# A change to a kernel

A Trainium2 kernel in raw Bass. Each change is traced through the code before it is run; then its result is given, and at the end why.

## The inputs

From the reference program:

~~~python
D_MODEL = 1024
BATCH = 1
SEQ = 512
DEPTH = 1
CHUNK = 64
QBLK = 128
N_MIXERS = 4
N_MEM = 256
ATT_HEADS = 16
ATT_HD = D_MODEL // ATT_HEADS
ML_HEADS = 4
ML_DK = D_MODEL // 2 // ML_HEADS
ML_DV = D_MODEL // ML_HEADS
GLA_HEADS = 4
GLA_DK = D_MODEL // 2 // GLA_HEADS
GLA_DV = D_MODEL // GLA_HEADS
GLA_RANK = 16
GLA_TAU = 16.0
XA_HEADS = 4
XA_HD = D_MODEL // XA_HEADS
D_FF = 2816
CONV_W = 3
DN_ALPHA = (2.0 * DEPTH) ** 0.25
DN_BETA = (8.0 * DEPTH) ** -0.25
LN_EPS = 1e-5
RMS_EPS = 1e-6
FOX_F_BIAS = 2.0
ML_F_BIAS = 3.0
SB_IN = 3 * D_MODEL
FOX_IN = 3 * D_MODEL + ATT_HEADS
ML_WIDTHS = [ML_HEADS * ML_DK, ML_HEADS * ML_DK, ML_HEADS * ML_DV, ML_HEADS * ML_DV, ML_HEADS, ML_HEADS]
GLA_WIDTHS = [GLA_HEADS * GLA_DK, GLA_HEADS * GLA_DK, GLA_HEADS * GLA_DV, GLA_HEADS * GLA_DV, GLA_RANK]
F32 = jnp.float32
HEAD_A = 64
N_HEADS_A = 8
C_A = N_HEADS_A * HEAD_A
R_DECAY = 64
R_ICLR = 64
R_VRES = 32
GN_EPS = HEAD_A * 1e-5
C_B = 512
C_C = 512
N_POOL_GROUPS = 4
def setup_inputs(seed=0):
    out = dict(first_inputs(seed))
    for name, value in second_inputs(seed + 1).items():
        if name != "x":
            out[name + "_2"] = value
    return out
def setup_inputs(seed=0):
    import zlib
    import numpy as np
    out = dict(_drawn_inputs(seed))
    spreads = {}
    factors = {'ffn_conv_b': 4.148,
     'rwkv_w_up_2': 28.766,
     'rwkv_a0_2': 4.333,
     'rwkv_k_k_2': 13.595,
     'rwkv_gn_b_2': 7.606,
     'rwkv_k_a_2': 2.693}
    for name, (base, spread) in spreads.items():
        noise = np.random.default_rng([zlib.crc32(name.encode()), seed]).standard_normal(out[name].shape)
        drawn = base * np.exp(spread * noise) if base else spread * noise
        out[name] = __import__('jax').numpy.asarray(drawn.astype(out[name].dtype))
    for name, factor in factors.items():
        out[name] = (out[name] * factor).astype(out[name].dtype)
    return out
~~~

## The kernel

This version passes the check below. Parts that the changes do not touch are left out, as marked.

~~~python
import numpy as np
from contextlib import ExitStack
import concourse.bass as bass
from concourse import mybir
F32 = mybir.dt.float32
F32R = mybir.dt.float32r
ALU = mybir.AluOpType
ACT = mybir.ActivationFunctionType
P = 128
SEQ = 512
MEM = 256
D = 1024
# ... lines 13 to 15 left out
XA_HEADS = 4
D_FF = 2816
FFB = D_FF // P
NS = SEQ // P
CA = 4
# ... lines 21 to 64 left out
CONST_WIDTHS = [("ident", P), ("mean", P), ("heads", P), ("suffix", P), ("all", P), ("never", P), ("strict", P),
# ... lines 66 to 80 left out
def build_block(nc, w, xT, memT, vec, const, small, pool_count, outT):
    ctx = ExitStack()
    with ctx:
# ... lines 84 to 175 left out
        rw_t = at("rw_t", [P, CA, SEQ], A0 + 68)
        lora = at("lora", [P, SEQ], A0 + 84)
        rw_ld = at("rw_ld", [P, CA, SEQ], 80)
        rw_n = at("rw_n", [P, CA, SEQ], 88)
        omm = at("omm", [P, 17], A0 + 88.5)
        rw_b = at("rw_b", [P, CA, SEQ], A0 + 90)
        cen = at("cen", [P, CA, NS], A0 + 88.75)
        oka = at("oka", [P, CA], A0 + 89.5)
        tiny = at("tiny", [P, 1], A0 + 89.75)
# ... lines 185 to 226 left out
        ps = ctx.enter_context(nc.psum_tensor("ps", [P, 8, 512], F32))
# ... lines 228 to 234 left out
        def C(name, n=P):
            return con[:, C0[name]:C0[name] + n]
        def V(name, j=0):
            return vcol[:, bass.ds(V0[name] + j, 1)]
        ident = C("ident")
# ... lines 240 to 251 left out
        XO_MEAN, XO_VAR = [6, 4], [7, 5]
# ... lines 253 to 258 left out
        HALF = [slice(0, SEQ // 2), slice(SEQ // 2, SEQ)]
        def xo_cols(n):
            half = XO_PARTS[n][1]
            return slice(0, SEQ) if half is None else HALF[half]
# ... lines 263 to 301 left out
        NORMS = {"wo": 0, "xo": 1, "down": 2}
# ... lines 303 to 348 left out
        rw_kk_s = sem("rw_kk")
# ... lines 350 to 353 left out
        rw_ss_mm_s = sem("rw_ss_mm")
        rw_sqrt_s = sem("rw_sqrt")
        rw_lc_s = sem("rw_lc")
        rw_e_s = sem("rw_e")
        rw_barg_s = sem("rw_barg")
        rw_bmm_s = sem("rw_bmm")
        rw_bonus_s = sem("rw_bonus")
        rw_bcopy_s = sem("rw_bcopy")
# ... lines 362 to 494 left out
        def _(pe):
# ... lines 496 to 681 left out
            def wo_sums():
                for n, (made, key, src) in enumerate(((acc_made, "acc_made", "acc"), (acc2_made, "acc2_made", "acc2"))):
                    pe.wait_ge(made, KB + BEFORE[key]["wo"])
                    pe.matmul(ps[:, 2 + n, :], C("mean"), norm_tile("wo", src)[:], start=True, stop=True).then_inc(sums_done, 1)
# ... lines 686 to 719 left out
            def half_sums(half):
                o = ps[:, SUM_BANK[half], HALF[0]]
                pe.wait_ge(acc2_made, KB + BEFORE["acc2_made"]["out"])
                pe.matmul(o, C("mean"), acc2[:, HALF[half]], start=True, stop=False)
                pe.wait_ge(sq_made, KB + half + BEFORE["sq_made"]["out"])
                pe.matmul(o, C("mean"), sqv[:, (KB - 1) % 2, HALF[half]], start=False, stop=True).then_inc(sums_done, 1)
# ... lines 726 to 765 left out
            def xa_values(h):
# ... lines 767 to 770 left out
                for d in range(2):
                    cols = slice((2 * h + d) * P, (2 * h + d + 1) * P)
# ... lines 773 to 793 left out
            def xo_sums(half, parts=range(2)):
                for n in parts:
                    made, src, bank = ((acc_made, acc, XO_MEAN[half]), (acc2_made, acc2, XO_VAR[half]))[n]
                    pe.wait_ge(made, BEFORE["acc_made" if n == 0 else "acc2_made"]["xo"] + 8 + 2 * half)
                    pe.matmul(ps[:, bank, HALF[half]], C("mean"), src[:, HALF[half]], start=True, stop=True).then_inc(sums_done, 1)
# ... lines 799 to 870 left out
                for c in range(DOWN_UNITS):
                    product(ps[:, bank, :], u + c, (u + c) % RING,
                            lambda k: f_hi[:, 8 * c + k, :], lambda k: f_lo[:, 8 * c + k, :],
                            (lambda k: (ff_made, 8 * c + k + 3)) if first else None,
                            blocks=min(8, FFB - 8 * c), k0=8 * c, last_k=FFB - 1,
                            between=between if c == DOWN_UNITS - 1 else None)
            pe.wait_ge(ff_conv, UP_BANKS + 2 * FFB - 3)
            down_tile(0, U0["down"], 0, first=True)
            pe.wait_ge(ff_conv, UP_BANKS + 2 * FFB)
            pe.wait_ge(evac, EV0["down"] + CREDIT)
            down_tile(1, U0["down"] + DOWN_UNITS, 1)
            for t in range(2, KB - 1):
                pe.wait_ge(y_made, t + (BEFORE["y_made"]["down"] + CREDIT - 1))
                down_tile(t, U0["down"] + DOWN_UNITS * t, t % 2)
            def joint_sums():
                for n, (at_n, src) in enumerate(((MU, acc), (VAR, acc2), (GB, acc5), (GY, acc4), (ROOT2, acc3))):
                    pe.wait_ge(acc_made, acc_done(KB - 1, (0, 2, 1, 3, 4)[n]))
                    pe.matmul(joint_place(0, at_n), C("mean"), src[:, HALF[0]], start=True, stop=True).then_inc(sums_done, 1)
            def joint_early():
                for at_n, src in ((MU, acc), (VAR, acc2), (GB, acc5), (GY, acc4), (ROOT2, acc3)):
                    pe.matmul(joint_place(1, at_n), C("mean"), src[:, HALF[1]], start=at_n in (MU, GB, GY), stop=False,
                              skip_group_check=True)
            def joint_late(src, table):
                for at_n, m in table:
                    pe.matmul(joint_place(1, at_n), m, src, start=False, stop=True, skip_group_check=True).then_inc(sums_done, 1)
            def joint_y_sums():
                pe.wait_ge(y_made, BEFORE["y_made"]["down"] + CREDIT + KB + 1)
                joint_late(Y[:, KB - 1, HALF[1]], ((MU, C("mean")), (GB, mean_g[:, 2, :]), (GY, mean_g[:, 1, :])))
            def joint_square_sums():
                pe.wait_ge(sq_made, BEFORE["sq_made"]["down"] + KB + 1)
                joint_late(sqv[:, (KB - 1) % 2, HALF[1]], ((VAR, C("mean")), (ROOT2, mean_g[:, 0, :])))
            def down_half(half):
                for c in range(DOWN_UNITS):
                    u = U0["down"] + DOWN_UNITS * (KB - 1) + c
                    for k in range(min(8, FFB - 8 * c)):
                        if not half and k % 4 == 0:
                            pe.wait_ge(wlo_made, 2 * u + 1 + k // 4)
                        if half and (c, k) == (0, 7):
                            joint_sums()
                        kk = 8 * c + k
                        wh, wl = unit_hi(u)[:, k * P:(k + 1) * P], unit_lo(u)[:, k * P:(k + 1) * P]
                        o = ps[:, DOWN_BANK[half], HALF[half]]
                        pe.matmul(o, wl, f_hi[:, kk, HALF[half]], start=(kk == 0), stop=False)
                        pe.matmul(o, wh, f_lo[:, kk, HALF[half]], start=False, stop=False)
                        mm = pe.matmul(o, wh, f_hi[:, kk, HALF[half]], start=False, stop=(kk == FFB - 1))
                    if half:
                        mm.then_inc(unit_done, 1)
                if not half:
                    mm.then_inc(half_tile_s, 1)
            pe.wait_ge(acc_made, BEFORE["acc_made"]["down"] + 1)
            pe.matmul(ps[:, 2, 0:3 * KB], C("mean"), gcol[:, 0:3, :].rearrange("p a n -> p (a n)"), start=True, stop=True).then_inc(sums_done, 1)
            down_half(0)
            pe.wait_ge(y_made, KB - 2 + (BEFORE["y_made"]["down"] + CREDIT))
            down_half(1)
            def shifted(t0, n):
                for t in range(t0, t0 + n):
                    b, bank = U0["rwkv"] + t, SHIFT_BANK[t]
                    before = [x for x in range(t) if SHIFT_BANK[x] == bank]
                    if before:
                        pe.wait_ge(rw_shifted_s, before[-1] + 1)
                    product(ps[:, bank, :], b, None, x_rows, x_rows_lo)
            FIRST = [(0, 0), (0, 1), (0, 2), (1, 0), (1, 1), (1, 2)] + [(n, k) for k in range(3, KB) for n in range(2)] +                 [(n, k) for n in range(2, 5) for k in range(KB)]
            SECOND = [(n, k) for k in range(4) for n in range(5)] + [(n, k) for n in range(5) for k in range(4, KB)]
            pe.wait_ge(evac, EV0["rwkv"] + CREDIT)
            pe.wait_ge(y_made, BEFORE["y_made"]["down"] + CREDIT + KB)
            joint_early()
            halves(U0["rwkv"], SHIFT_BANK, "pre", 0, FIRST, {FIRST.index((0, 1)): joint_y_sums,
                                 FIRST.index((1, 0)): joint_square_sums,
                                 FIRST.index((2, 0)): lambda: pe.wait_ge(centred, BEFORE["centred"]["down"] + KB),
                                 FIRST.index((3, 0)): lambda: pe.wait_ge(normed, BEFORE["normed"]["down"] + KB),
                                 FIRST.index((4, 0)): lambda: pe.wait_ge(x_scaled, KB)})
            halves(U0["rwkv"], SHIFT_BANK, "pre", 1, SECOND, {})
            pe.wait_ge(small_in_s, 16)
            pe.wait_ge(rw_tanh_s, 1)
            for part in range(2):
                for j in range(CA):
                    if part:
                        pe.wait_ge(rw_sig_s, j + 1)
                    pe.matmul(ps[:, 4 + j, :], w_small[64 * part:64 * part + 64, 0, j * P:(j + 1) * P],
# ... lines 950 to 964 stand in the diff
                return tile[rows, j, c * CH:(c + 1) * CH]
            def half(d):
                return slice(HB * d, HB * d + HB)
            def chunk_scores(c, q, bank, n):
                for h in heads_of(q):
                    rows = half(h % 2)
                    o = ps[:, bank + h % 4, :].rearrange("p (a n m) -> p a n m", a=2, n=2)[:, :, n, :]
                    mm = pe.matmul(o, chunk((rw_a, rw_k)[n], h // 2, c, rows),
                                   rw_rkk[rows, h // 2::2 * CA, c * CH:(c + 1) * CH],
                                   start=True, stop=True, skip_group_check=True)
                if n:
                    mm.then_inc(ch_scored_s, 1)
            def later_scores(c, q):
                if q == 0:
                    pe.wait_ge(ch_tok_s, 3 * c)
                    if c >= 2:
                        pe.wait_ge(ch_y_s, c - 1)
                        pe.wait_ge(ch_s_s, c - 1)
                else:
                    pe.wait_ge(ch_d_s, 4 * c + 2)
                    pe.wait_ge(ch_m_s, 2 * c + 1)
                chunk_scores(c, q, 4, 0)
            def turned_x(c, g):
                pe.wait_ge(ch_t0_s, 2 * c + g + 1)
                if c:
                    pe.wait_ge(ch_rb_s, 2 * (NL * c - 1) + g + 1)
                    pe.wait_ge(ch_xt_s, 2 * (NL * c - 1) + g + 1)
                for h in range(4):
                    for d in range(2):
                        mm = pe.matmul(ps[half(1 - d), g, h * HB:(h + 1) * HB], XT[half(d), c % 2, g, 1, h, :],
                                       levels[half(d), len(LEVELS), :], start=True, stop=True)
                mm.then_inc(ch_x0mm_s, 1)
            def turn(c):
                if not c:
                    pe.wait_ge(ch_d_s, 4)
                    pe.wait_ge(ch_m_s, 2)
                for n, tile in enumerate((rw_a, rw_k, rw_v)):
                    if c >= 2 and n == 1:
                        pe.wait_ge(ch_y_s, c)
                    if c and n == 2:
                        pe.wait_ge(ch_s_s, c)
                    for j in range(CA):
                        mm = pe.transpose(ps[:, (6, 7, 4)[n], j * P:(j + 1) * P], chunk(tile, j, c), ident)
                    mm.then_inc(ch_turned_s, 1)
            def placed(c, h, bank):
                if c and h >= 4:
                    return ps[half(1 - h % 2), 7, (h // 2 - 2) * P:(h // 2 - 1) * P]
                return ps[half(h % 2), bank, (h // 2) * P:(h // 2 + 1) * P]
            def right_side(c):
                pe.wait_ge(ch_mask_s, 2 * c + 2)
                pe.wait_ge(ch_tok_s, 3 * c + 3)
                if c:
                    pe.wait_ge(ch_s_s, c)
                    for h in (0, 1, 4, 5, 2, 3, 6, 7):
                        r = half(h % 2)
                        pe.matmul(placed(c, h, 6), St[r, h // 2, :], rw_rkk[r, 2 * CA + h // 2, c * CH:(c + 1) * CH],
                                  start=(h % 4 < 2), stop=False, skip_group_check=True)
                for h in range(8):
                    r = half(h % 2)
                    mm = pe.matmul(placed(c, h, 6), tok[:, 2, h // 2, r], M[c % 2][:, h, 2, :],
                                   start=(c == 0 and h < 2), stop=True, skip_group_check=True)
                mm.then_inc(ch_rmm_s, 1)
            def right_side_turned(c):
                pe.wait_ge(ch_rt_s, c + 1)
                for j in range(CA):
                    mm = pe.transpose(ps[:, 7, j * P:(j + 1) * P], sa[:, j * P:(j + 1) * P], ident)
                mm.then_inc(ch_rhmm_s, 1)
            def corner_first(c):
                if c < NS - 1:
                    pe.wait_ge(ch_d_s, 4 * c + 8)
                    pe.wait_ge(ch_m_s, 2 * c + 4)
                pe.wait_ge(ch_xt_s, 2 * NL * (c + 1))
                for n in range(4):
                    for g in range(2):
                        mm = pe.matmul(ps[half(1 - g), 4, n * HB:(n + 1) * HB], blk[HB:P, c % 2, 4 * g + n, HB:P],
                                       XT[HB:P, c % 2, g, 0, n, :], start=True, stop=True)
                mm.then_inc(ch_e1mm_s, 1)
            def corner(c):
                pe.wait_ge(ch_e1_s, c + 1)
# ... lines 1044 to 1118 left out
            def level(c, l):
# ... lines 1120 to 1135 left out
                for g in range(2):
# ... lines 1137 to 1143 left out
                    for h in range(4):
                        cols = slice((4 + h) * HB, (5 + h) * HB)
# ... lines 1146 to 1150 left out
            pe.wait_ge(rw_barg_s, CA + 1)
            pe.wait_ge(rw_bcopy_s, 1)
# ... lines 1153 to 1155 left out
            shifted(14, 1)
# ... lines 1157 to 1160 left out
            shifted(15, 1)
            for g in range(2):
                turned_x(0, g)
            shifted(16, 1)
# ... lines 1165 to 1198 left out
            def head_sums(hi, lo):
                for j in range(CA):
                    pe.matmul(ps[:, 4 + j, :], heads_r[:], lo[:, j, :], start=True, stop=False)
                    mm = pe.matmul(ps[:, 4 + j, :], heads_r[:], hi[:, j, :], start=False, stop=True)
                mm.then_inc(gn_mm_s, 1)
# ... lines 1204 to 1206 left out
            head_sums(y_hi, y_lo)
# ... lines 1208 to 1210 left out
            head_sums(sq_hi, sq_lo)
# ... lines 1212 to 1228 left out
            def seventh(out, wh, wl, hi, lo, start=False):
                for k in range(QB):
                    cols = slice(k * P, (k + 1) * P)
# ... lines 1232 to 1239 left out
            def gate_pair(p, b, i=0, first=False):
                left, right = (slice(0, UNIT // 2), slice(UNIT // 2, UNIT))
# ... lines 1242 to 1306 left out
        def _(act):
            act.preload_act_table_set("natural_log_exp_and_others")
            act.sem_inc(evac, CREDIT)
            def split_hi(b, i=0, step=0, parts=range(2)):
# ... lines 1311 to 1315 left out
                for part in parts:
                    cols = slice(part * UNIT // 2, (part + 1) * UNIT // 2)
# ... lines 1318 to 1328 left out
            act.activation(suffix[:], C("suffix"), ACT.Copy).then_inc(mask_made, 1)
            act.activation(every[:], C("all"), ACT.Copy).then_inc(mask_made, 1)
            act.activation(ident_r[:], ident, ACT.Copy).then_inc(mask_made, 1)
            act.activation(never[:, 0, :], C("never"), ACT.Copy).then_inc(mask_made, 1)
            act.activation(never[:, 1, :], C("never"), ACT.Copy).then_inc(mask_made, 1)
# ... lines 1334 to 1342 left out
            def pair(g):
                u, last = PAIR_UNIT[g], g == PAIRS - 1
                for h in range(2):
# ... lines 1346 to 1356 left out
                    act.activation(soft[h][:], soft[h][:], ACT.Ln, bias=1.0).then_inc(sb_ln, 1)
# ... lines 1358 to 1406 left out
            def statistics(n, both=True):
# ... lines 1408 to 1411 left out
                act.activation(norm_tile(n, "rstd")[:], norm_tile(n, "rstd")[:], ACT.Ln).then_inc(ln_made, 1)
# ... lines 1413 to 1416 left out
            def scale_shift(n):
                v = KB * NORMS[n]
                with act.Fori(0, KB) as k:
                    act.wait_ge(normed, k + 1 + BEFORE["normed"][n])
                    shift = V("ln_b", v + k)
                    act.activation(x_hi[:, k, :], Y[:, k, :], ACT.Identity, bias=shift).then_inc(xhi_made, 1)
                    act.activation(H[:, k, :], Y[:, k, :], ACT.Identity, bias=shift).then_inc(h_made, 1)
# ... lines 1424 to 1429 left out
            def xa_soft(h):
# ... lines 1431 to 1433 left out
                for t in range(NS):
                    act.activation(prob[:, h % 2, t, :], ps[:, 2 + t // 2, (t % 2) * MEM:(t % 2 + 1) * MEM], ACT.Exp,
                                   bias=soft_max[:, h, t:t + 1], scale=float(D // XA_HEADS) ** -0.5,
# ... lines 1437 to 1468 left out
            def xo_root(half):
                cols = HALF[half]
                act.wait_ge(var_made, half + 1 + BEFORE["var_made"]["xo"])
                act.activation(rstd[:, cols], rstd[:, cols], ACT.Ln).then_inc(ln_made, 1)
                act.wait_ge(ln_made, half + 1 + BEFORE["ln_made"]["xo"])
                act.activation(ps[:, XO_VAR[half], cols], rstd[:, cols], ACT.Exp, scale=-0.5).then_inc(rstd_made, 1)
            def xo_shift(half, k):
                cols, shift = HALF[half], V("ln_b", KB * NORMS["xo"] + k)
                act.wait_ge(normed, KB * half + k + 1 + BEFORE["normed"]["xo"])
                act.activation(x_hi[:, k, cols], Y[:, k, cols], ACT.Identity, bias=shift).then_inc(xhi_made, 1)
                act.activation(H[:, k, cols], Y[:, k, cols], ACT.Identity, bias=shift).then_inc(h_made, 1)
# ... lines 1480 to 1501 left out
            def ff_taken(t, i=0):
# ... lines 1503 to 1505 left out
                act.activation(conv[:, t % UP_BANKS, :], ps[:, t % UP_BANKS, :], ACT.Identity,
                               scale=V("ffn_conv", (4 + t % 2) * FFB + p),
                               bias=V("ffn_conv_b", (t % 2) * FFB + p)).then_inc(evac, 1)
# ... lines 1509 to 1539 left out
            for k in range(KB - 1):
                for c in range(DOWN_UNITS):
                    if c == DOWN_UNITS - 1:
                        down_square(k, slice(0, SEQ), k)
# ... lines 1544 to 1550 left out
            def joint_root(half, n, place):
                at_n = 2 * half + n + 1
                act.wait_ge(var_made, at_n + BEFORE["var_made"]["down"])
                act.activation(rstd[:, HALF[half]], rstd[:, HALF[half]], ACT.Ln).then_inc(ln_made, 1)
                act.wait_ge(ln_made, at_n + BEFORE["ln_made"]["down"])
                act.activation(joint_place(half, place), rstd[:, HALF[half]], ACT.Exp, scale=-0.5).then_inc(rstd_made, 1)
            def h_made_of(half, k):
                act.wait_ge(normed, KB * half + k + 1 + BEFORE["normed"]["down"])
                act.activation(H[:, k, HALF[half]], Y[:, k, HALF[half]], ACT.Identity,
                               bias=V("ln_b", KB * NORMS["down"] + k)).then_inc(h_made, 1)
            def x_hi_of(half, k):
                act.wait_ge(x_scaled, KB * half + k + 1)
                act.activation(x_hi[:, k, HALF[half]], Y[:, k, HALF[half]], ACT.Copy).then_inc(xhi_made, 1)
            split_hi(U0["rwkv"])
            joint_square(0)
            joint_mean_square(0)
            joint_root(0, 0, ROOT)
            h_made_of(0, 0)
            joint_root(0, 1, ROOT2)
            h_made_of(0, 1)
            for k in range(KB):
                x_hi_of(0, k)
                if k + 2 < KB:
                    h_made_of(0, k + 2)
                if k == 0:
                    joint_square(1)
                    act.dma_start(w_small[:], small.rearrange("p (a n) -> p a n", n=SEQ)).then_inc(small_in_s, 16)
                if k in (0, 1):
                    split_hi(U0["rwkv"] + 1, parts=[k])
                if k in (3, 4):
                    split_hi(U0["rwkv"] + 2, parts=[k - 3])
                if k == 5:
                    joint_mean_square(1)
                if k >= 6:
                    split_hi(U0["rwkv"] + k - 3)
            joint_root(1, 0, ROOT)
            h_made_of(1, 0)
            joint_root(1, 1, ROOT2)
            h_made_of(1, 1)
            for k in range(KB):
                x_hi_of(1, k)
                if k + 2 < KB:
                    h_made_of(1, k + 2)
                if k == 4:
                    split_hi(U0["rwkv"] + 5)
            def scaled(t):
                b = U0["rwkv"] + t
                dst = rw_rk[:, t - 1, :] if 1 <= t <= 8 else rw_vz[:, t - 9, :] if t else lora[:]
                act.wait_ge(unit_done, b + CREDIT + 1)
                act.activation(dst, ps[:, SHIFT_BANK[t], :], ACT.Identity, scale=omm[:, (t - 1) % 17:(t - 1) % 17 + 1]).then_inc(evac, 1)
            def shifted(t):
                split_hi(U0["rwkv"] + t + 2)
                scaled(t)
            act.wait_ge(rw_cols_s, 3)
            scaled(0)
            act.wait_ge(rw_shifted_s, 1)
            act.activation(lora[0:64, :], lora[0:64, :], ACT.Tanh).then_inc(rw_tanh_s, 1)
            for t in range(1, 5):
                scaled(t)
            for part, (dst, bias) in enumerate(((rw_ld, "w0"), (rw_a, "a0"))):
                if part:
                    split_hi(U0["rwkv"] + 6)
                for j in range(CA):
                    act.wait_ge(rw_lora_mm_s, 4 * part + j + 1)
                    act.activation(dst[:, j, :], ps[:, 4 + j, :], ACT.Sigmoid, bias=V(bias, j)).then_inc(rw_sig_s, 1)
            for j in range(CA):
                act.wait_ge(rw_sig_s, CA + j + 1)
                act.activation(rw_f[:, j, :], rw_a[:, j, :], ACT.Identity, bias=oka[:, j:j + 1],
                               scale=V("k_a", j)).then_inc(rw_f_s, 1)
            act.preload_act_table_set("natural_log_exp_and_others")
            shifted(5)
            shifted(6)
            act.wait_ge(rw_lc_s, 2)
            act.activation(rw_e[:], rw_L[:], ACT.Exp, scale=-DECAY).then_inc(rw_e_s, 1)
            act.wait_ge(rw_e_s, 1)
            act.activation(rw_L[:], rw_L[:], ACT.Exp, scale=DECAY).then_inc(rw_e_s, 1)
            def key_scaled(j):
                act.wait_ge(rw_shifted_s, 5 + j + 1)
                act.activation(rw_n[:, j, :], rw_k[:, j, :], ACT.Square, scale=V("k_k", j)).then_inc(rw_kk_s, 1)
                act.activation(rw_kk[:, j, :], rw_k[:, j, :], ACT.Identity, scale=V("k_k", j)).then_inc(rw_kk_s, 1)
            shifted(7)
            act.activation(rw_ld[:], rw_ld[:], ACT.Exp, scale=DECAY).then_inc(rw_e_s, 1)
            act.activation(gfac[:], gfac[:], ACT.Exp, scale=DECAY).then_inc(rw_e_s, 1)
            key_scaled(0)
            key_scaled(1)
            shifted(8)
# ... lines 1637 to 1650 stand in the diff
            def scores_taken(c, q, bank):
                act.wait_ge(ch_scored_s, 2 * c + q + 1)
                hs = slice(4 * q, 4 * q + 4)
                act.activation(blk[0:HB, c % 2, hs, 0:HB], ps[HB:P, bank:bank + 4, 2 * P + HB:3 * P], ACT.Copy).then_inc(ch_lower_s, 1)
                act.wait_ge(ch_d_s, 2 * (2 * c + q) + 1)
                act.activation(blk[HB:P, c % 2, hs, :], ps[0:HB, bank:bank + 4, 2 * P:3 * P], ACT.Copy)
                act.wait_ge(ch_d_s, 2 * (2 * c + q) + 2)
                act.activation(M[c % 2][:, hs, 0:2, :].rearrange("p h a n -> p h (a n)"), ps[:, bank:bank + 4, 0:2 * P], ACT.Copy)
                act.activation(M[c % 2][:, hs, 2, :], ps[:, bank:bank + 4, 3 * P:4 * P], ACT.Copy).then_inc(ch_m_s, 1)
            def x_first(c, g):
                act.wait_ge(ch_x0mm_s, 2 * c + g + 1)
                act.activation(XT[:, c % 2, g, 0, :, :], blocks(g, 0, 4 * HB), ACT.Copy).then_inc(ch_x0_s, 1)
            def early(c, l):
                if l == 1 and c:
                    right_side_taken(c - 1)
                if l == 2 and c:
                    rh_taken(c - 1)
                if l == 3 and c:
                    y_taken(c - 1)
            def after(c, l):
                if l == 1 and c:
                    corner_taken(c - 1)
                if l == 2 and c:
                    sa_taken(c - 1)
                if l == (3 if c else 1):
                    for n in range(3):
                        act.wait_ge(ch_turned_s, 3 * c + n + 1)
                        act.activation(tok[:, n, :, :], ps[:, (6, 7, 4)[n], :].rearrange("p (j n) -> p j n", n=P),
                                       ACT.Copy).then_inc(ch_tok_s, 1)
                if l >= 4 and c < NS - 1:
                    scores_taken(c + 1, l - 4, 4)
            def right_side_taken(c):
                act.wait_ge(ch_rmm_s, c + 1)
                if c == 0:
                    act.activation(sa[:], ps[:, 6, :], ACT.Copy).then_inc(ch_rt_s, 1)
                    return
                act.activation(sa[:, 0:2 * P], ps[:, 6, 0:2 * P], ACT.Copy)
                act.activation(sa[0:HB, 2 * P:4 * P], ps[HB:P, 7, 0:2 * P], ACT.Copy)
                act.activation(sa[HB:P, 2 * P:4 * P], ps[0:HB, 7, 0:2 * P], ACT.Copy).then_inc(ch_rt_s, 1)
            def rh_taken(c):
                act.wait_ge(ch_rhmm_s, c + 1)
                act.activation(rh[:], ps[:, 7, :], ACT.Copy).then_inc(ch_rh_s, 1)
            def corner_taken(c):
                act.wait_ge(ch_t12mm_s, c + 1)
                for g in range(2):
                    ins = act.activation(TF[0:HB, 4 * g:4 * g + 4, HB:P], blocks(5, 0, 4 * HB)[HB * g:HB * (g + 1)], ACT.Copy)
                ins.then_inc(ch_t12_s, 1)
            def sa_taken(c):
                act.wait_ge(ch_samm_s, c + 1)
                act.activation(sa[:], ps[:, 7, :], ACT.Copy).then_inc(ch_sa_s, 1)
            def y_taken(c):
                act.wait_ge(ch_ymm_s, c + 1)
                cols = slice(c * CH, (c + 1) * CH)
                if c == 0:
                    act.activation(rw_r[:, :, cols], ps[:, 5, :].rearrange("p (j n) -> p j n", n=P), ACT.Copy).then_inc(ch_y_s, 1)
                    return
                act.activation(rw_r[:, 0:2, cols], ps[:, 5, 0:2 * P].rearrange("p (j n) -> p j n", n=P), ACT.Copy)
                for r in range(2):
                    ins = act.activation(rw_r[HB * r:HB * r + HB, 2:4, cols],
                                         ps[HB - HB * r:P - HB * r, 7, 0:2 * P].rearrange("p (j n) -> p j n", n=P), ACT.Copy)
                ins.then_inc(ch_y_s, 1)
            scores_taken(0, 0, 4)
            shifted(14)
            scores_taken(0, 1, 4)
            shifted(15)
            for g in range(2):
                x_first(0, g)
            shifted(16)
            for c in range(NS):
                for l in range(1, NL + 1):
                    idx = 2 * (NL * c + l - 1)
                    early(c, l)
                    for g in range(2):
                        act.wait_ge(ch_r_s, idx + g + 1)
                        if idx:
                            act.wait_ge(ch_xy_s, idx + g - 1)
                        if g and together(c, l):
                            act.activation(R1[0:HB, g, :, :], blocks(g, 0, 4 * HB)[HB:P], ACT.Copy)
                            act.activation(R1[HB:P, g, :, :], blocks(g, 0, 4 * HB)[0:HB], ACT.Copy).then_inc(ch_rb_s, 1)
# ... lines 1730 to 1757 left out
            act.activation(heads_r[:], C("heads"), ACT.Copy)
# ... lines 1759 to 1766 left out
            for j in range(CA):
                act.activation(rw_L[:, j, :], rw_L[:, j, :], ACT.Identity, bias=V("gn_b", j)).then_inc(gn_act_s, 1)
# ... lines 1769 to 1775 left out
            act.activation(g_rs[:], g_rs[:], ACT.Ln).then_inc(gn_act_s, 1)
# ... lines 1777 to 1817 left out
            def pair_hi(u, part):
                slot, cols = u % RING, slice(part * UNIT // 2, (part + 1) * UNIT // 2)
# ... lines 1820 to 1900 left out
            for half in range(2):
# ... lines 1902 to 1909 left out
                act.activation(rstd[:, cols], rstd[:, cols], ACT.Ln).then_inc(ln_made, 1)
# ... lines 1911 to 1919 left out
        def _(pool):
            def split_lo(b, i=0, step=0, parts=range(2)):
                for part in parts:
                    cols = slice(part * UNIT // 2, (part + 1) * UNIT // 2)
                    pool.wait_ge(whi_made, 2 * step * i + (2 * b + part + 1))
                    pool.tensor_tensor(unit_lo(b)[:, cols], unit_stage(b)[:, cols], unit_hi(b)[:, cols].bitcast(F32),
                                       ALU.subtract).then_inc(wlo_made, 1)
            def splits(first, n):
                with pool.Fori(0, n // RING) as i:
                    for j in range(RING):
                        split_lo(first + j, i, RING)
                for u in range(first + n // RING * RING, first + n):
                    split_lo(u)
            splits(0, UNITS_OF["sb"] + AHEAD)
            def split_x(n):
                with pool.Fori(0, KB) as k:
                    pool.wait_ge(h_made, k + 1 + BEFORE["h_made"][n])
                    pool.wait_ge(xhi_made, k + 1 + BEFORE["xhi_made"][n])
                    pool.tensor_tensor(x_lo[:, k, :], H[:, k, :], x_hi[:, k, :].bitcast(F32),
                                       ALU.subtract).then_inc(x_ready, 1)
            splits(U0["wo"] + AHEAD, KB + 1)
            split_x("wo")
            splits(U0["xq"] + 2, KB + 1)
            splits(U0["xo"] + AHEAD, KB - AHEAD)
            for t in range(UP_HALVES):
                split_lo(U0["up"] + t)
            def up_x_lo(half, k):
                pool.wait_ge(h_made, KB * half + k + 1 + BEFORE["h_made"]["xo"])
                pool.wait_ge(xhi_made, KB * half + k + 1 + BEFORE["xhi_made"]["xo"])
                pool.tensor_tensor(x_lo[:, k, HALF[half]], H[:, k, HALF[half]], x_hi[:, k, HALF[half]].bitcast(F32),
                                   ALU.subtract).then_inc(x_ready, 1)
            for half in range(2):
                for k in range(KB):
                    up_x_lo(half, k)
            split_lo(U0["up"] + 4)
            pool.sem_inc(ff_made, 2)
            def ff_low(p, slot):
                pool.wait_ge(ff_hi, p + 1)
                pool.tensor_tensor(f_lo[:, p, :], conv[:, slot, :], f_hi[:, p, :].bitcast(F32),
                                   ALU.subtract).then_inc(ff_made, 1)
            def ff_unit(t, i=0):
                if t and t % 2 == 0:
                    ff_low(UP_TURN // 2 * i + t // 2 - 1, (t - 2) % UP_BANKS)
                if t > 1:
                    split_lo(U0["up"] + t + AHEAD, i, UP_TURN)
            for t in range(UP_BANKS):
                ff_unit(t)
            with pool.Fori(0, (2 * FFB - UP_BANKS) // UP_TURN) as i:
                for t in range(UP_BANKS, UP_BANKS + UP_TURN):
                    ff_unit(t, i)
            for t in range(UP_BANKS + (2 * FFB - UP_BANKS) // UP_TURN * UP_TURN, 2 * FFB):
                ff_unit(t)
            ff_low(FFB - 1, (2 * FFB - 2) % UP_BANKS)
            splits(U0["down"] + AHEAD, DOWN_UNITS * KB - AHEAD + 1)
            def x_lo_of(half, k):
                pool.wait_ge(xhi_made, KB * half + k + 1 + BEFORE["xhi_made"]["pre"])
                pool.tensor_tensor(x_lo[:, k, HALF[half]], Y[:, k, HALF[half]], x_hi[:, k, HALF[half]].bitcast(F32),
                                   ALU.subtract).then_inc(x_ready, 1)
            for k in range(KB):
                x_lo_of(0, k)
                if k in (1, 2):
                    split_lo(U0["rwkv"] + 1, parts=[k - 1])
                if k in (4, 5):
                    split_lo(U0["rwkv"] + 2, parts=[k - 4])
            for t in range(3, 5):
                split_lo(U0["rwkv"] + t)
            for k in range(KB):
                x_lo_of(1, k)
                if k == 4:
                    split_lo(U0["rwkv"] + 5)
            for t in range(6, 12):
                split_lo(U0["rwkv"] + t)
            split_lo(U0["rwkv"] + 12)
            pool.wait_ge(rw_barg_s, CA)
            pool.wait_ge(rw_e_s, 1)
            for j in range(CA):
                if j == 1:
                    split_lo(U0["rwkv"] + 13)
                pool.tensor_tensor(rw_k[:, j, :], rw_k[:, j, :], rw_e[:, j, :], ALU.mult).then_inc(rw_kt_s, 1)
            for t in range(14, 16):
# ... lines 2000 to 2006 stand in the diff
            pool.wait_ge(levels_in_s, 32)
            def level_mask(l):
                return levels[:, l:l + 1, :].to_broadcast([P, 4, HB])
            def t_first(c, g):
                pool.wait_ge(ch_d_s, 2 * (2 * c + g) + 2)
                T = XT[:, c % 2, g, 1, :, :]
                pool.tensor_tensor(T, T, level_mask(len(LEVELS)), ALU.add).then_inc(ch_t0_s, 1)
            def masked(c, l, g):
                before = 2 * (NL * c + l - 2) + g + 1
                if before > 0:
                    pool.wait_ge(ch_r_s, before)
                if l == 1:
                    pool.wait_ge(ch_m_s, 2 * c + g + 1)
                hs = slice(4 * g, 4 * g + 4)
                pool.tensor_tensor(Mk[:, hs, :], blk[:, c % 2, hs, 0:HB], level_mask(l), ALU.mult).then_inc(ch_mk_s, 1)
            def triangles(c, q):
                pool.wait_ge(ch_m_s, 2 * c + q + 1)
                pool.tensor_tensor(scr[:, 2 * c + q + 1:2 * c + q + 2], scr[:, 0:1], scr[:, 0:1], ALU.mult)
                hs = slice(4 * q, 4 * q + 4)
                m = M[c % 2][:, hs, 0:2, :]
                pool.affine_select(m, m, pattern=[[0, 4], [0, 2], [1, P]], compare_op=ALU.is_ge,
                                   fill=0.0, base=0, channel_multiplier=-1)
                m = M[c % 2][:, hs, 2, :]
                pool.affine_select(m, m, pattern=[[0, 4], [1, P]], compare_op=ALU.is_gt,
                                   fill=0.0, base=0, channel_multiplier=-1).then_inc(ch_mask_s, 1)
            t_first(0, 0)
            masked(0, 1, 0)
            split_lo(U0["rwkv"] + 16)
            t_first(0, 1)
            masked(0, 1, 1)
            for q in range(2):
                triangles(0, q)
            for j in range(2):
                split_lo(U0["conv"] + j)
            for c in range(NS):
                for l in range(2, NL + 1):
                    for g in range(2):
                        masked(c, l, g)
                    if c and l in (2, 3):
                        triangles(c, l - 2)
                    if c == 0 and l == 4:
                        split_lo(U0["conv"] + 2)
                if c < NS - 1:
                    for g in range(2):
                        t_first(c + 1, g)
                        masked(c + 1, 1, g)
            def conv_lo(t):
                pool.wait_ge(cv_hi_s, t + 1)
                pool.tensor_tensor(ys_lo[:, CA + t, :], cb[:, t % 2, 2, :], ys_hi[:, CA + t, :].bitcast(F32),
                                   ALU.subtract).then_inc(cv_lo_s, 1)
            for j in range(16):
                split_lo(U0["conv"] + AHEAD + j)
                if j >= 6 and j % 4 == 2:
                    conv_lo((j - 6) // 4)
                if j == 8:
                    pool.wait_ge(gn_hi_s, 1)
                    pool.tensor_tensor(ys_lo[:, 0:CA, :], g_sq[:], ys_hi[:, 0:CA, :].bitcast(F32), ALU.subtract).then_inc(gn_lo_s, 1)
                if j == 14:
                    conv_lo(CA - 1)
            def pool_lo(j):
                pool.wait_ge(pl_hi_s, j + 1)
                pool.tensor_tensor(ys_lo[:, 2 * CA + j, :], cb[:, j % 2, 2, :], ys_hi[:, 2 * CA + j, :].bitcast(F32),
                                   ALU.subtract).then_inc(pl_lo_s, 1)
            for j in range(CA):
                for c in range(2):
                    split_lo(U0["pool"] + 2 * j + c + AHEAD)
                    if j and c == 0:
                        pool_lo(j - 1)
            def pair_lo(p, n):
                u, part, after = ((0, 0, 3), (1, 1, 1), (0, 1, 4), (1, 0, 2))[n]
                b = U0["branch"] + 3 * p
                slot, cols = (b + u) % RING, slice(part * UNIT // 2, (part + 1) * UNIT // 2)
                pool.wait_ge(whi_made, 2 * b + n + 1)
                pool.wait_ge(st_sum_s, 4 * p + after)
                pool.tensor_tensor(w_lo[:, slot, cols], stage[:, slot, cols], w_hi[:, slot, cols].bitcast(F32),
                                   ALU.subtract).then_inc(wlo_made, 1)
            def pair_los(p):
                for n in range(4):
                    pair_lo(p, n)
# ... lines 2086 to 2115 left out
        def _(dve):
# ... lines 2117 to 2123 left out
            for a, (k0, k1) in enumerate(X_PIECES):
                at_a = slice(k0, k1)
# ... lines 2126 to 2131 left out
            for a in range(2):
                at_a = slice(4 * a, 4 * a + 4)
# ... lines 2134 to 2253 left out
            def xa_parts(h):
                two = slice(2 * h, 2 * h + 2)
# ... lines 2256 to 2263 left out
                two = slice(2 * h * P, (2 * h + 2) * P)
# ... lines 2265 to 2378 left out
            for n, c in enumerate((0, 3, 4)):
                ins = dve.tensor_scalar(mean_g[:, n, :], C("mean"), gcol[:, c, KB - 1:KB], None, ALU.mult)
# ... lines 2381 to 2387 left out
            def joint_add(k, cols, n):
                y, sq = Y[:, k, cols], sqv[:, k % 2, cols]
                dve.wait_ge(y_made, n + 1 + CREDIT + BEFORE["y_made"]["down"])
                for j, (t, src, c) in enumerate(((acc, y, None), (acc5, y, 4), (acc2, sq, None), (acc4, y, 3), (acc3, sq, 0))):
# ... lines 2392 to 2394 left out
                    if c is None:
                        ins = dve.tensor_tensor(t[:, cols], t[:, cols], src, ALU.add)
                    else:
                        ins = dve.scalar_tensor_tensor(out=t[:, cols], in0=src, scalar=gcol[:, c, k:k + 1], in1=t[:, cols],
                                                       op0=ALU.mult, op1=ALU.add)
                    ins.then_inc(acc_made, 1)
            for k in range(KB - 1):
                dve.wait_ge(unit_done, U0["down"] + DOWN_UNITS * (k + 1) + CREDIT)
                joint_y(k, slice(0, SEQ), k % 2, k)
                joint_add(k, slice(0, SEQ), k)
# ... lines 2405 to 2447 left out
            dve.memset(tiny[:], TINY).then_inc(rw_cols_s, 1)
# ... lines 2449 to 2508 left out
            dve.wait_ge(rw_kk_s, 2 * CA)
            dve.wait_ge(rw_shifted_s, 9)
            link(dve.tensor_tensor(rw_k, rw_k, rw_f[:], ALU.mult))
            for j in range(CA):
                dve.scalar_tensor_tensor(out=rw_t[:, j, :], in0=rw_r[:, j, :], scalar=V("r_k", j), in1=rw_k[:, j, :],
                                         op0=ALU.mult, op1=ALU.mult).then_inc(rw_barg_s, 1)
            shift(9)
            dve.wait_ge(rw_barg_s, CA)
# ... lines 2517 to 2519 left out
            dve.wait_ge(rw_sqrt_s, 2)
            link(dve.scalar_tensor_tensor(out=rw_kk[:], in0=rw_n[:], scalar=1e12, in1=rw_kk[:], op0=ALU.min, op1=ALU.mult))
# ... lines 2522 to 2524 left out
            dve.sem_inc(rw_barg_s, 1)
# ... lines 2526 to 2528 left out
            def lower(c, q, bank):
                dve.wait_ge(ch_scored_s, 2 * c + q + 1)
                for d in range(2):
                    rows = slice(HB * d, HB * d + HB)
# ... lines 2533 to 2536 left out
            def bonus(j):
                dve.wait_ge(rw_bcopy_s, 1)
                dve.wait_ge(rw_shifted_s, 13)
                dve.tensor_tensor(rw_L[:, j, :], rw_b[:, j, :], rw_v[:, j, :], ALU.mult).then_inc(rw_bonus_s, 1)
# ... lines 2541 to 2552 left out
            def update_turned(c, l, g):
# ... lines 2554 to 2559 left out
                for d in range(2):
                    rows = slice(HB * d, HB * d + HB)
# ... lines 2562 to 2658 left out
            for j in range(CA):
                src = cb[:, j % 2, 0, :]
# ... lines 2661 to 2663 left out
                width, cur, n = 1, src, 0
# ... lines 2665 to 2670 left out
                dve.tensor_tensor(pld[:, j % 2, :], pld[:, j % 2, :], src, ALU.subtract).then_inc(pl_pooled_s, 1)
# ... lines 2672 to 2733 left out
            def last_scale(half, i):
                two = slice(2 * i, 2 * i + 2)
# ... lines 2736 to 2738 left out
            for half in range(2):
# ... lines 2740 to 2746 left out
                two = slice(KB - 2, KB)
# ... lines 2748 to 2813 left out
~~~

## The check

Each version is built for the chip and then run in the instruction-level simulator with its race detector on. The run must end, and the outputs must be finite and agree with the reference within bounds. A version can fail by a data race, a semaphore race, a deadlock, NaN or inf, wrong values, a read of memory that it has not written, or a refusal by the build. The simulator fills memory that was never written with NaN and refuses most reads of bytes that still belong to an earlier tile.

## Change 1, to the kernel above

~~~diff
--- before.py
+++ after.py
@@ -950,15 +950,23 @@
                               lora[64 * part:64 * part + 64, :], start=True, stop=True).then_inc(rw_lora_mm_s, 1)
             shifted(5, 5)
             pe.wait_ge(rw_sig_s, 8)
-            for j in range(CA):
-                pe.wait_ge(rw_kk_s, 2 * j + 2)
-                pe.matmul(ps[:, 4 + j, :], C("heads"), rw_n[:, j, :], start=True, stop=True).then_inc(rw_ss_mm_s, 1)
-            shifted(10, 1)
+            def head_sums(src, j):
+                for turned in range(2):
+                    for r in (slice(0, 64), slice(64, 128)):
+                        o = slice(64 - r.start, 128 - r.start) if turned else r
+                        mm = pe.matmul(ps[o, 4 + j + turned, :], C("heads")[r, r], src[r, j + turned, :], start=True, stop=True)
+                return mm
+            for j in (0, 2):
+                pe.wait_ge(rw_kk_s, 2 * j + 4)
+                mm = head_sums(rw_n, j)
+            mm.then_inc(rw_ss_mm_s, 1)
+            shifted(10, 2)
             pe.wait_ge(rw_sqrt_s, 1)
-            for j in range(CA):
-                pe.wait_ge(rw_barg_s, j + 1)
-                pe.matmul(ps[:, 4 + j, :], C("heads"), rw_t[:, j, :], start=True, stop=True).then_inc(rw_bmm_s, 1)
-            shifted(11, 3)
+            for j in (0, 2):
+                pe.wait_ge(rw_barg_s, j + 2)
+                mm = head_sums(rw_t, j)
+            mm.then_inc(rw_bmm_s, 1)
+            shifted(12, 2)
             def heads_of(q):
                 return range(4 * q, 4 * q + 4)
             def chunk(tile, j, c, rows=slice(0, P)):
@@ -1637,14 +1645,19 @@
             key_scaled(2)
             key_scaled(3)
             shifted(9)
-            act.wait_ge(rw_ss_mm_s, CA)
-            act.activation(rw_n[:], ps[:, 4:8, :], ACT.Ln, bias=tiny[:]).then_inc(rw_sqrt_s, 1)
+            act.wait_ge(rw_ss_mm_s, 1)
+            act.activation(rw_n[:, 0::2, :], ps[:, 4:8:2, :], ACT.Ln, bias=tiny[:])
+            act.activation(rw_n[0:64, 1::2, :], ps[64:128, 5:8:2, :], ACT.Ln, bias=tiny[64:128])
+            act.activation(rw_n[64:128, 1::2, :], ps[0:64, 5:8:2, :], ACT.Ln, bias=tiny[0:64]).then_inc(rw_sqrt_s, 1)
             act.wait_ge(rw_sqrt_s, 1)
             act.activation(rw_n[:], rw_n[:], ACT.Exp, scale=-0.5).then_inc(rw_sqrt_s, 1)
             shifted(10)
-            act.wait_ge(rw_bmm_s, CA)
-            act.activation(rw_b[:], ps[:, 4:8, :], ACT.Copy).then_inc(rw_bcopy_s, 1)
-            for t in range(11, 14):
+            shifted(11)
+            act.wait_ge(rw_bmm_s, 1)
+            act.activation(rw_b[:, 0::2, :], ps[:, 4:8:2, :], ACT.Copy)
+            act.activation(rw_b[0:64, 1::2, :], ps[64:128, 5:8:2, :], ACT.Copy)
+            act.activation(rw_b[64:128, 1::2, :], ps[0:64, 5:8:2, :], ACT.Copy).then_inc(rw_bcopy_s, 1)
+            for t in range(12, 14):
                 shifted(t)
             def blocks(bank, a, b):
                 return ps[:, bank, a:b].rearrange("p (h n) -> p h n", n=HB)
@@ -2000,7 +2013,7 @@
                 split_lo(U0["rwkv"] + t)
             pool.wait_ge(rw_barg_s, CA + 1)
             pool.wait_ge(rw_kt_s, CA)
-            pool.wait_ge(rw_bmm_s, CA)
+            pool.wait_ge(rw_bmm_s, 1)
             pool.memset(TF[:], 0.0).then_inc(ch_zero_s, 1)
             pool.memset(scr[:], 0.0).then_inc(ch_zero_s, 1)
             pool.wait_ge(ch_zero_s, 2)
~~~

### Trace

1. Hunks in order.
   - PE: four full `C("heads")` matmuls over `rw_n` become `head_sums(rw_n, j)` for j = 0, 2, built from 64x64 pieces into banks 4 to 7. `rw_ss_mm_s` now gets one increment.
   - PE: `shifted(10, 1)` becomes `shifted(10, 2)`, the same split is applied to `rw_t` with one increment of `rw_bmm_s`, and `shifted(11, 3)` becomes `shifted(12, 2)`.
   - ACT: the Ln into `rw_n` becomes three activations, `shifted(11)` moves before the `rw_bmm_s` wait, and the copy into `rw_b` becomes three activations.
   - Pool: `wait_ge(rw_bmm_s, CA)` becomes `wait_ge(rw_bmm_s, 1)`.

2. Placement of the sums. For j = 0, turned = 0, r = 0:64 gives o = 0:64 in bank 4 from `src[0:64, 0]`, and r = 64:128 gives o = 64:128. With turned = 1, r = 0:64 gives o = 64:128 in bank 5 from `src[0:64, 1]`, and r = 64:128 gives o = 0:64. For j = 2 the banks are 6 and 7. The reader takes `rw_n[:, 0::2, :]` from `ps[:, 4:8:2, :]`, that is slots 0, 2 from banks 4, 6. It takes `rw_n[0:64, 1::2]` from `ps[64:128, 5:8:2]`, slots 1, 3 from banks 5, 7. Head rows 0:64 of slot 1 went to 64:128 and come back to 0:64, and the other half mirrors this. Every partition of every bank is written before it is read.

3. Do the diagonal blocks give the same sums? `C("heads")` was multiplied whole before. The blocks left out couple different heads, and `HEAD_A` is 64, so a sum per head has zeros there. Block `[r, r]` keeps the constant that this half used. The later `head_sums(y_hi, y_lo)` binds its own definition before its call, so the reused name does not reach it; the first two calls use the new definition. The constant's construction is left out, but the name and use agree with a block-diagonal matrix.

4. Legality of the matmuls. K = 64 with stationary width 64, N = 512 fp32 fills one 2 KiB bank. Starts 0 and 64 are tile starts. Could the row tiles collide in a bank? Row tile 0 writes bank 4 partitions 0:64 and row tile 64 writes 64:128; in bank 5 these are exchanged. The Trainium skill's PSUM page reports the measured collision between row tiles for one bank x quadrant, while also quoting a vendor warning that different row tiles must not use one bank at once. These outputs also have different column tiles and disjoint quadrants. `turned_x` has this very geometry, `ps[half(1 - d), g, ...]` from `XT[half(d), ...]`, in a version the check accepts. Each `start=True` clears bits only in its own two quadrants, and nothing accumulates across calls. No loss of a sum arises.

5. Producer waits. `key_scaled(j)` raises `rw_kk_s` by 2, the Square first. At j = 0 the wait is 4, covering slots 0 and 1. At j = 2 it is 8, covering 2 and 3, and 8 is the full total. DVE raises `rw_barg_s` once per slot: the waits are 2 and 4, right for slots 0:2 and 2:4. The fifth increment, `dve.sem_inc(rw_barg_s, 1)`, is not needed here.

6. Does one increment cover eight pieces? There are eight matmuls per stage, and the increment sits on the last, bank 7 with r = 64:128. The tensor engine page states that matmuls finish in program order and that a single increment on the last is sound. ACT waits for 1 before reading banks 4 to 7 and overwriting `rw_n`; both the PSUM read and the SBUF overwrite are covered. The printed waiters of `rw_ss_mm_s` and `rw_bmm_s` are ACT and Pool, and all now ask for 1. Waiters in lines left out cannot be seen.

7. ACT triples. The last of the three increments `rw_sqrt_s` to 1, then ACT waits 1 before the Exp that reads all of `rw_n`. PE waits `rw_sqrt_s` 1 before it overwrites banks 4 to 7. ScalarE's queue is strict FIFO, and `right_side_taken` in the passing code likewise increments only on its third activation. DVE still waits for 2, and the total is still 2. The `rw_bcopy_s` total stays 1; PE waits for it before `chunk_scores` may reuse bank 4 upward, as does `bonus` before reading `rw_b`.

8. ACT operands. Input `ps[64:128, 5:8:2, :]` and output `rw_n[0:64, 1::2, :]` have shape [64, 2, 512] each. Bias `tiny[64:128]` is [64, 1] on the input's partitions, and the other half uses `tiny[0:64]`. `dve.memset(tiny[:], TINY)` fills all 128 rows. A move from one half to another on ACT is also in `scores_taken`. The steps in dim 1 are whole slots within a partition, so no partition stepping arises.

9. Moved `shifted(11)`: can it deadlock? PE runs sums, unit 10, unit 11, then waits `rw_sqrt_s` 1. ACT runs Ln, Exp, `shifted(10)`, `shifted(11)`, then waits for `rw_bmm_s`. For unit 11, hi halves come from ACT `shifted(9)` (`split_hi` of 11) and lo halves from Pool's `range(6, 12)` loop, ahead of Pool's `rw_barg_s` wait. PE may also wait `before[-1] + 1`, at most `rw_shifted_s` 11. DVE reaches the shift of 10 with needs printed as `rw_barg_s` 4 and `rw_sqrt_s` 2; both rest on the first sums, not on the bonus matmuls. `scaled(11)` waits for unit 11, which PE issues before the bonus sums. `split_hi` of 13 needs at most an older ring unit, no later than 11 for any ring of two or more. The chain has no cycle.

10. Does unit 11 land in banks 4 to 7? `SHIFT_BANK` is left out. In the old order PE issued unit 11 straight after the bonus matmuls without waiting for `rw_bcopy_s`, which would have raced ACT's copy had its bank been among them, unless a shifted wait covered it. So an outside bank is what the passing code implies, and then the pending Ln read is untouched. The write of `scaled(11)` goes to `rw_vz[:, 2, :]`, earlier now than the last read of `rw_t` (A0 + 68 to A0 + 76). Slots 0 and 1 already were written before that read. The address of `rw_vz` is left out, so an overlap at slot 2 alone cannot be shown. This is the main unseen point.

11. Pool's wait. The increment on the last bonus matmul means all reads of `rw_t` are over, as four did before, so Pool's wait proves as much as before.

12. Weighing: no printed line yields a failure. The riskiest new access is the crossed read of banks 5 and 7 with its single increment, closed by `act.wait_ge(rw_bmm_s, 1)` on the last in-order matmul. The remaining doubt is the earlier write of `rw_vz` slot 2. The forecast is a pass.

Verdict before the run: it passes the check (chance of passing: 84 in 100).

### Result

The version passed the check. It also gave the right result on a Trainium2 chip.

## Why change 1 passed

A near version deadlocked:

~~~text
DeadlockException: Deadlock detected!
simulate(): machine quiescent with 64 timeline(s) still parked — deadlock:
  core 0 I-10441: parked on SemWait { wait: SyncWait { sync_type: semaphore, id: 197, ant_name: Some("ch_x0mm"), wait_mode: sem_ge_imm, wait_value: Some(1), wait_reg: None }, receive_overhead_ns: 8 }
  core 0 I-11951: parked on SemWait { wait: SyncWait { sync_type: semaphore, id: 184, ant_name: Some("rw_bmm"), wait_mode: sem_ge_imm, wait_value: Some(4), wait_reg: None }, receive_overhead_ns: 35 }
[cut]
~~~

From that version to this one:

~~~diff
--- before.py
+++ after.py
@@ -2014,5 +2014,5 @@
             pool.wait_ge(rw_barg_s, CA + 1)
             pool.wait_ge(rw_kt_s, CA)
-            pool.wait_ge(rw_bmm_s, CA)
+            pool.wait_ge(rw_bmm_s, 1)
             pool.memset(TF[:], 0.0).then_inc(ch_zero_s, 1)
             pool.memset(scr[:], 0.0).then_inc(ch_zero_s, 1)
~~~

The change cuts the producers of `rw_bmm_s` from four increments to one: `then_inc(rw_bmm_s, 1)` moves from each full matmul to `mm.then_inc(rw_bmm_s, 1)` after both `head_sums(rw_t, j)` calls. Every waiter must follow. ACT's does, with `act.wait_ge(rw_bmm_s, 1)`, and Pool's does, with `pool.wait_ge(rw_bmm_s, 1)`.

The near version kept `CA`, which is 4, in Pool. Its message shows the wait on `rw_bmm` for 4 parked, and no printed line could raise the semaphore beyond 1. Pool then never reached `t_first(0, 0)`, so `ch_t0_s` stayed 0. `turned_x` waits for it before its matmuls, so `ch_x0mm_s` was not raised either. The other parked wait, `ch_x0mm` for 1, is likely ACT's `x_first(0, 0)`. That counting rule comes from the code and the message.

Waiting for 1 is also enough to protect the data. The increment sits on the eighth and last matmul of the stage, and the Trainium skill's tensor engine page says matmuls complete in program order. All reads of `rw_t` and all writes of banks 4 to 7 are therefore over. The crossed halves in banks 5 and 7 are undone by ACT's reads of `ps[64:128, 5:8:2, :]` and `ps[0:64, 5:8:2, :]`.

The trace in hindsight. The forecast was right. One sentence of step 9 is false: it says that `rw_barg_s` 4 and `rw_sqrt_s` 2 both rest on the first sums. Only `rw_sqrt_s` does; the four increments of `rw_barg_s` come from DVE's own products into `rw_t`, after its waits for `rw_kk_s` and `rw_shifted_s`. Neither rests on the bonus matmuls, so the step's conclusion stands. Steps 6 and 11 decided it: one increment on the last of eight matmuls, with both printed waiters lowered to 1. The trace did not spell out that leaving Pool at `CA` would hang, but it checked that value.

Step 10 inferred the bank of unit 11 from the old order and left the address of `rw_vz` open; both rest on left-out lines, as does part of step 9 on when the shift of 10 runs. The clean simulator run settles that no race, deadlock or wrong value arises there in that run. The right result on the chip supports the row-tile placement of step 4, whose outputs lie in different quadrants.

To carry over. When several per-slot increments are merged into one on the last matmul, find every engine that waits on that semaphore and check its value against the new total, then check that the last matmul covers all the reads and writes the old count protected.
